# A change to a kernel

A Trainium2 kernel in raw Bass for eight cores. Each change is traced through the code before it is run; then its result is given, and at the end why.

## The inputs

From the reference program:

~~~python
D_MODEL = 1024
BATCH = 2
SEQ = 8192
DEPTH = 2
N_MEM = 256
D_A = D_MODEL // 2
D_B = D_MODEL // 2
A_KERNEL = 31
B_KERNEL = 3
D_EVEN_IN = 2 * D_A + 3 * D_B
CHUNK = 128
C_GROUPS = 8
D_C = D_MODEL
C_GROUP_DIM = D_C // C_GROUPS
XA_HEADS = 4
XA_HEAD_DIM = D_MODEL // XA_HEADS
D_FF = ((8 * D_MODEL // 3 + 255) // 256) * 256
N_EVEN = (DEPTH + 1) // 2
N_ODD = DEPTH // 2
RMS_EPS = 1e-6
LN_EPS = 1e-5
kernel_name = 'hybrid_conv_sgu_memxattn_encoder'
def setup_inputs(seed: int = 0) -> dict:
    key = jax.random.key(seed)
    ks = iter(jax.random.split(key, 40))
    def nrm(shape, scale):
        return jax.random.normal(next(ks), shape, jnp.float32) * scale
    def gain(shape):
        return 1.0 + 0.1 * jax.random.normal(next(ks), shape, jnp.float32)
    D = D_MODEL
    return {
        'x': nrm((BATCH, SEQ, D), 1.0),
        'mem': nrm((BATCH, N_MEM, D), 1.0),
        'g_mix': gain((DEPTH, D)),
        'g_xattn': gain((DEPTH, D)),
        'g_mem': gain((DEPTH, D)),
        'g_ffn': gain((DEPTH, D)),
        'g_final': gain((D,)),
        'ev_w_in': nrm((N_EVEN, D, D_EVEN_IN), D ** -0.5),
        'ev_a_conv_w': nrm((N_EVEN, A_KERNEL, D_A), A_KERNEL ** -0.5),
        'ev_a_conv_b': nrm((N_EVEN, D_A), 0.02),
        'ev_a_ln_g': gain((N_EVEN, D_A)),
        'ev_a_ln_b': nrm((N_EVEN, D_A), 0.02),
        'ev_b_conv_w': nrm((N_EVEN, B_KERNEL, D_B), B_KERNEL ** -0.5),
        'ev_b_conv_b': nrm((N_EVEN, D_B), 0.02),
        'ev_w_out': nrm((N_EVEN, D_A + D_B, D), (D_A + D_B) ** -0.5),
        'od_w_in': nrm((N_ODD, D, 2 * D_C), D ** -0.5),
        'od_c_ln_g': gain((N_ODD, D_C)),
        'od_c_ln_b': nrm((N_ODD, D_C), 0.02),
        'od_w_s': nrm((N_ODD, C_GROUPS, CHUNK, CHUNK), CHUNK ** -0.5),
        'od_b_s': gain((N_ODD, C_GROUPS, CHUNK)),
        'od_w_out': nrm((N_ODD, D_C, D), D_C ** -0.5),
        'xa_w_q': nrm((DEPTH, D, D), D ** -0.5),
        'xa_w_k': nrm((DEPTH, D, D), D ** -0.5),
        'xa_w_v': nrm((DEPTH, D, D), D ** -0.5),
        'xa_w_o': nrm((DEPTH, D, D), D ** -0.5),
        'ffn_w_gate': nrm((DEPTH, D, D_FF), D ** -0.5),
        'ffn_w_up': nrm((DEPTH, D, D_FF), D ** -0.5),
        'ffn_w_down': nrm((DEPTH, D_FF, D), D_FF ** -0.5),
    }
~~~

## The kernel

This version passes the check below. Parts that the changes do not touch are left out, as marked.

~~~python
import numpy as np
import concourse.bass as bass
import concourse.mybir as mybir
from concourse.bass_utils import run_bass_kernel_spmd
F32 = mybir.dt.float32
BF16 = mybir.dt.bfloat16
AF = mybir.ActivationFunctionType
ALU = mybir.AluOpType
NCORES = 8
D = 1024
KC = 8
SEQ = 8192
TCORE = 2048
TH = 1024
NHALF = 2
TT = 512
NTT = TH // TT
HALO = 16
XROWS = TH + 2 * HALO
# ... lines 20 to 27 stand in the diff
SB_LIMIT = 229376
V_GMIX, V_GXA, V_GMEM, V_GFFN, V_GFIN = 0, 16, 32, 48, 64
V_CAB, V_LAG, V_LAB, V_CBW, V_CBB, V_LCG, V_LCB, NV = 72, 104, 136, 168, 180, 184, 192, 200
NPH = 8
CPB = 128 // NPH
NG = 512 // CPB
# ... lines 34 to 45 stand in the diff
    def __init__(self, items):
        self.items = items
        self.i = 0
    def next(self):
        it = self.items[self.i % len(self.items)]
        self.i += 1
        return it
class Prog:
    ENGS = ("pe", "act", "dve", "pool", "sp")
    def __init__(self):
        self.streams = {e: [] for e in self.ENGS}
        self.dma_cnt = {}
        self.final_dma = set()
# ... lines 59 to 64 stand in the diff
                deps[id(s.w)] = s.w
        for s in writes:
            if s.w is not None:
                deps[id(s.w)] = s.w
            for r in s.r.values():
                deps[id(r)] = r
        for s in reads:
            s.r[eng if dma is None else ("dma", id(o))] = o
        for s in writes:
            s.w = o
            s.r = {}
        deps.pop(id(o), None)
        o.deps = []
        for d in deps.values():
            if d.dma is None and dma is None and d.eng == "pe" and eng == "pe":
                continue
            o.deps.append(d)
            if d.dma is None:
                d.need_inc = True
        if dma is not None:
            self.dma_cnt[dma] = self.dma_cnt.get(dma, 0) + 16
            o.dma_val = self.dma_cnt[dma]
        self.streams[eng].append(o)
        return o
# ... lines 89 to 99 left out
    def emit(self, nc, block, esem, dsem):
        def make(name):
            ops = self.streams[name]
            def body(e):
                waited = {}
                for o in ops:
                    need = {}
                    for d in o.deps:
                        if d.dma is not None:
                            key, val, h = ("d", d.dma), d.dma_val, dsem[d.dma]
                        else:
                            key, val, h = ("e", d.eng, d.idx[0]), d.idx[1], esem[(d.eng, d.idx[0])]
                        if need.get(key, (0, None))[0] < val:
                            need[key] = (val, h)
                    for key, (val, h) in need.items():
                        if key[0] == "e":
                            later = [k for k in waited if k[0] == "e" and k[1] == key[1] and k[2] > key[2]]
                            if later:
                                continue
                        if waited.get(key, 0) < val:
                            e.wait_ge(h, val)
                            waited[key] = val
                    ins = o.fn(e)
                    if o.dma is not None:
                        ins.then_inc(dsem[o.dma], 16)
# ... lines 125 to 135 left out
class Buf:
    __slots__ = ("t", "slot", "dma")
    def __init__(self, t, slot, dma=None):
        self.t = t
        self.slot = slot
        self.dma = dma
class Builder:
    def __init__(self):
        self.nc = bass.Bass("TRN2", target_bir_lowering=False)
        self.P = Prog()
        self.off = SB_BASE
        self.bank_i = 0
        self.ws_i = 0
# ... lines 149 to 152 left out
        self.diag_done = False
# ... lines 154 to 156 left out
    def sb(self, name, shape, dtype):
        sz = 4 if dtype == F32 else 2
        n = 1
        for s in shape[1:]:
            n *= s
        off = (self.off + 31) // 32 * 32
        t = self.nc.alloc_sbuf_tensor_at(name, list(shape), dtype, offset=off)
        self.off = off + n * sz
        assert self.off <= SB_LIMIT, (name, self.off)
        return t
    def _declare_dram(self):
        nc = self.nc
        def din(name, shape):
            return nc.dram_tensor(name, list(shape), F32, kind="ExternalInput").ap()
        self.x_in = din("x_in", [NHALF, D, XROWS])
        self.mem = din("mem", [D, NMEM])
        self.vecs = din("vecs", [128, NV])
# ... lines 174 to 179 stand in the diff
        self.ev_w_out = din("ev_w_out", [D, D])
        self.od_w_in = din("od_w_in", [D, 2048])
        self.od_w_out = din("od_w_out", [D, D])
        self.xa_w = {n: din("xa_w_" + n, [2, D, D]) for n in "qkvo"}
        self.ffn_w_gate = din("ffn_w_gate", [2, D, DFF])
        self.ffn_w_up = din("ffn_w_up", [2, D, DFF])
        self.ffn_w_down = din("ffn_w_down", [2, DFF, D])
        self.out = nc.dram_tensor("out", [D, TCORE], F32, kind="ExternalOutput").ap()
# ... lines 188 to 195 stand in the diff
        self.hTh_s = [S(f"hTh{k}") for k in range(KC)]
        self.nTh = self.sb("nTh", [128, KC, 2 * HALO], BF16)
        self.nTh_s = [S(f"nTh{k}") for k in range(KC)]
# ... lines 199 to 204 left out
        self.wt = self.sb("wt", [128, NG * NSH * NPH], BF16)
        self.wt_s = S("wt")
        self.mask = self.sb("mask", [128, CPB], BF16)
        self.mask32 = self.sb("mask32", [128, CPB], F32)
        self.mask_s = S("mask")
# ... lines 210 to 221 stand in the diff
        self.t32 = Ring([Buf(self.sb(f"t32_{i}", [128, TT], F32), S(f"t32_{i}")) for i in range(4)])
        self.memnT = self.sb("memnT", [128, 2, KC, NMEM], BF16)
        self.memnT_s = [S("memnT0"), S("memnT1")]
        self.sgb = self.sb("sgb", [128, 8, 128], F32)
        self.sgb_s = S("sgb")
        self.small = self.sb("small", [128, 16], F32)
        self.small_s = S("small")
        self.epsc = self.sb("epsc", [128, 2], F32)
        self.epsc_s = S("epsc")
        u0 = self.off
        self.mst = self.sb("mst", [128, KC, NMEM], F32)
        self.mst_s = S("mst")
        self.off = u0
        self.yA = self.sb("yA", [128, 4, TH], BF16)
        self.yAp_s = [[S(f"yA{k}_{p}") for p in range(NPH)] for k in range(4)]
        self.yA_s = [[ps, ps] for ps in self.yAp_s]
# ... lines 238 to 264 stand in the diff
        self.y_s = [[S(f"y{k}_{t}") for t in range(NTT)] for k in range(KC)]
        self.v_ln = self.sb("v_ln", [128, 8, D], BF16)
        self.v_ln_s = [S(f"v_ln{c}") for c in range(8)]
        u_end = max(u_end, self.off)
        self.off = u0
        self.vg4 = self.sb("vg4", [128, 4, D], F32)
        self.vg4_s = [S(f"vg4_{c}") for c in range(4)]
        self.off = u0
        self.qT = self.sb("qT", [128, KC, TH], BF16)
        self.qT_s = [[S(f"qT{k}_{t}") for t in range(NTT)] for k in range(KC)]
        self.oT = self.sb("oT", [128, KC, TH], BF16)
        self.oT_s = [[S(f"oT{k}_{t}") for t in range(NTT)] for k in range(KC)]
        self.pT = Ring([Buf(self.sb(f"pT{i}", [128, 2, TT], BF16), S(f"pT{i}")) for i in range(2)])
        self.kT = self.sb("kT", [128, KC, NMEM], BF16)
        self.kT_s = [S(f"kT{m}") for m in range(KC)]
        self.vv = self.sb("vv", [128, 2, D], BF16)
        self.vv_s = [S(f"vv{m}") for m in range(2)]
        u_end = max(u_end, self.off)
        self.off = u0
        self.hid = self.sb("hid", [128, FC, TH], BF16)
        self.hid_s = [[S(f"hid{f}_{t}") for t in range(NTT)] for f in range(FC)]
        u_end = max(u_end, self.off)
        self.off = u_end
        self.union_slot = S("union")
        self.ps = [nc.alloc_psum_tensor(f"ps{i}", [128, TT], F32) for i in range(8)]
        self.ps_s = [S(f"ps{i}") for i in range(8)]
    def bank(self):
        for _ in range(16):
            b = self.bank_i % 8
            self.bank_i += 1
            if b in self.reserved:
                continue
            sl = self.ps_s[b]
            if sl.w is not None and not sl.r:
                continue
            return b
        raise RuntimeError("no free PSUM bank")
    def push(self, key, fn, lag=2):
        self.dq.append((fn, key, self.tickc + lag))
# ... lines 304 to 309 left out
    def want(self, key):
        while any(e[1] == key for e in self.dq):
            self.dq.pop(0)[0]()
# ... lines 313 to 321 left out
    def norm_job(self, key, src_k, src_s, n, gcol, dst_k, dst_s):
        P = self.P
        st = {"b": None, "cnt": 0, "r": None}
        def sq(k):
            if st["b"] is None:
                st["b"] = self.bank()
                self.reserved.add(st["b"])
            b = st["b"]
            ps = self.ps[b]
            first, last = st["cnt"] == 0, st["cnt"] == KC - 1
            st["cnt"] += 1
            q = self.sqr.next()
            P.add("act", lambda e: e.activation(out=q.t[:, 0:n], in_=src_k(k), func=AF.Square),
                  reads=[src_s[k]], writes=[q.slot])
            P.add("pe", lambda e: e.matmul(ps[:, 0:n], lhsT=self.ones[:, :], rhs=q.t[:, 0:n], start=first, stop=last),
                  reads=[q.slot, self.ones_s], writes=[self.ps_s[b]])
# ... lines 338 to 350 left out
        j.key, j.sq, j.rstd, j.scale, j.st = key, sq, rstd, scale, st
# ... lines 352 to 356 left out
    def push_finish(self, j, lag):
        self.push(j.key, j.rstd, lag)
        for k in range(0, KC, 2):
            self.push(j.key, lambda k=k: (j.scale(k), j.scale(k + 1)), lag)
    def main_job(self, h, tt, gcol):
        hb, hs = self.htile(h, tt)
        sl = slice(tt * TT, (tt + 1) * TT)
        return self.norm_job(("n", tt), lambda k: hb[:, k, :], hs, TT,
                             gcol, lambda k: self.nT[:, k, sl], [self.nT_s[k][tt] for k in range(KC)])
    def final_job(self, h, tt):
# ... lines 367 to 373 stand in the diff
        hb, hs = self.htile(h, tt)
        c0 = h * TH + tt * TT
        def piece(k):
            j.scale(k)
            j.scale(k + 1)
            self.P.add("sp", lambda e: e.dma_start(
                out=self.out[k * 128:(k + 2) * 128, c0:c0 + TT].rearrange("(k p) c -> p k c", p=128),
                in_=hb[:, k:k + 2, :]), reads=[hs[k], hs[k + 1]], dma=f"os{k // 2}_{h}{tt}")
            self.P.final_dma.add(f"os{k // 2}_{h}{tt}")
        for k in range(0, KC, 2):
            self.push(j.key, lambda k=k: piece(k), 1)
    def union_switch(self, new_slots):
        pass
    def mm_group(self, b, pairs, n, reads, split=None):
        ps = self.ps[b]
        out = ps[:, 0:n] if split is None else ps[:, 0:n].rearrange("p (a b) -> p a b", a=split)
        np_ = len(pairs)
        def fn(e):
            ins = None
            for i, (l, r) in enumerate(pairs):
                ins = e.matmul(out, lhsT=l, rhs=r, start=(i == 0), stop=(i == np_ - 1))
            return ins
        o = self.P.add("pe", fn, reads=reads, writes=[self.ps_s[b]])
# ... lines 397 to 410 stand in the diff
        if extra_sub is not None:
            self.P.add("dve", lambda e: e.tensor_scalar(out=t.t[:, 0:n], in0=ps[:, 0:n], scalar1=scale, scalar2=eps,
                                                        op0=ALU.mult, op1=ALU.add),
                       reads=[self.ps_s[b]], writes=[t.slot])
# ... lines 415 to 435 left out
    def linear(self, slab, slab_s, mloc, kc, rhs_k, rhs_s, n, split=None):
        b = self.bank()
        pairs = [(slab[:, k, mloc * 128:(mloc + 1) * 128], rhs_k(k)) for k in range(kc)]
        self.mm_group(b, pairs, n, reads=[slab_s] + list(rhs_s), split=split)
        return b
    def tok(self, t):
        return lambda k, tt: t[:, k, tt * TT:(tt + 1) * TT]
    def residual_add(self, b, m, tt, phased=False):
        hb, hs = self.htile(self.h, tt)
        h, ps = hb[:, m, :], self.ps[b][:, :]
        if phased:
            h = h.rearrange("p (m q) -> p m q", q=NPH)
# ... lines 448 to 473 stand in the diff
            block(sl1[0], sl1[1], 1, 512, 1)
        else:
            for s_ in range(D // 128):
# ... lines 477 to 484 stand in the diff
        P.add("sp", lambda e: e.dma_start(out=self.vec[:, :], in_=self.vecs), writes=[self.vec_s], dma="vec")
        P.add("pool", lambda e: e.memset(self.ident[:, :], 0.0), writes=[self.ident_s])
# ... lines 487 to 504 left out
        P = self.P
# ... lines 506 to 510 left out
    def setup_ws(self, half):
        P = self.P
        if half == 0:
            P.add("pool", lambda e: e.dma_start(out=self.w_sT[:, :, :], in_=self.od_w_s), writes=[self.w_sT_s],
                  dma="w_s")
        b2 = self.bank()
        ps2 = self.ps[b2]
        P.add("pe", lambda e: e.matmul(ps2[:, :], lhsT=self.ones[:, :], rhs=self.w_sT[:, half * 4:(half + 1) * 4, :],
                                       start=True, stop=True),
              reads=[self.w_sT_s, self.ones_s], writes=[self.ps_s[b2]])
        for gl in range(4):
            g = half * 4 + gl
            P.add("dve", lambda e, g=g, gl=gl: e.scalar_tensor_tensor(
# ... lines 524 to 538 stand in the diff
            P.add("pool", lambda e, j=j: e.tensor_tensor(
                out=self.diagB[:, j, :, :],
# ... lines 541 to 543 left out
    def setup_mem(self):
        ms = [self.mst_s] * KC
        jobs = [self.norm_job("setup", lambda k: self.mst[:, k, :], ms, NMEM, V_GMEM + l * 8,
# ... lines 547 to 551 left out
        for k in range(KC):
            self.push("setup", lambda k=k: (j0.scale(k), j1.scale_with(j0, k)), 6)
    def x_dma(self, h, tt):
        hb, hs = self.htile(h, tt)
        for k in range(0, KC, 2):
            self.P.add("sp", lambda e, k=k: e.dma_start(
# ... lines 558 to 569 stand in the diff
    def load_halo(self):
        jh = self.norm_job("halo", lambda k: self.hTh[:, k, :], self.hTh_s, 2 * HALO, V_GMIX,
                           lambda k: self.nTh[:, k, :], self.nTh_s)
        for k in range(KC):
            self.push("halo", lambda k=k: jh.sq(k), 1)
        self.push_finish(jh, 1)
    def l0_mixer(self):
        P = self.P
        W = self.ev_w_in
        tiles = [(tt, TT) for tt in range(NTT)] + [(-1, 2 * HALO)]
        def rhs_of(tt):
            if tt >= 0:
                self.want(("n", tt))
                sl = slice(tt * TT, (tt + 1) * TT)
                return (lambda k: self.nT[:, k, sl]), [self.nT_s[k][tt] for k in range(KC)]
            self.want("halo")
# ... lines 586 to 601 stand in the diff
        for tt, n in tiles:
            self.tick_n = 3 if tt == 0 else 2
            for j in range(4):
                rk, rs = rhs_of(tt)
                bv = self.linear(svs[j // 2][0], svs[j // 2][1], j % 2, KC, rk, rs, n)
                bg = self.linear(sgs[j // 2][0], sgs[j // 2][1], j % 2, KC, rk, rs, n)
# ... lines 608 to 616 left out
                for m0, w, i0 in pieces:
                    P.add("dve", lambda e, t=t, bv=bv, j=j, m0=m0, w=w, i0=i0: e.tensor_tensor(
                        out=self.a_ext[:, j, :, m0:m0 + w],
                        in0=self.ps[bv][:, i0:i0 + w * NPH].rearrange("p (m q) -> p q m", q=NPH),
                        in1=t.t[:, i0:i0 + w * NPH].rearrange("p (m q) -> p q m", q=NPH), op=ALU.mult),
                        reads=[self.ps_s[bv], t.slot], writes=[self.a_ext_s[j]])
# ... lines 623 to 637 stand in the diff
                bc = self.linear(sc, sc_s, j, KC, rk, rs, n)
                t = self.t32.next()
                P.add("act", lambda e, t=t, bh=bh, n=n: e.activation(out=t.t[:, 0:n], in_=self.ps[bh][:, 0:n],
                                                                     func=AF.Copy),
                      reads=[self.ps_s[bh]], writes=[t.slot])
                pieces = [(1 + tt * TT, 0, TT)] if tt >= 0 else [(0, HALO - 1, 1), (1 + TH, HALO, 1)]
                for o0, i0, w in pieces:
                    P.add("dve", lambda e, t=t, bc=bc, o0=o0, i0=i0, w=w: e.tensor_tensor(
                        out=self.b_ext[:, j, o0:o0 + w], in0=self.ps[bc][:, i0:i0 + w],
                        in1=t.t[:, i0:i0 + w], op=ALU.mult),
                        reads=[self.ps_s[bc], t.slot], writes=[self.b_ext_s[j]])
        def conv(j):
            for x in range(2):
# ... lines 651 to 668 stand in the diff
                    op=ALU.add), reads=[self.ps_s[b], self.vec_s], writes=[self.ac_s[q]])
                src = self.ac[:, 4 * q:4 * q + 4, :].rearrange("p a b -> p (a b)")
                for i, (ring, f) in enumerate(((self.acb, AF.Copy), (self.sqa, AF.Square))):
                    u = ring.next()
                    P.add("act", lambda e, u=u, f=f, src=src: e.activation(out=u.t[:, :], in_=src, func=f),
                          reads=[self.ac_s[q]], writes=[u.slot])
# ... lines 675 to 690 left out
        mr, rstd = self.rsr.next(), self.rsr.next()
# ... lines 692 to 696 left out
        P.add("dve", lambda e: e.tensor_tensor(out=t2.t[:, 0:ML], in0=mr.t[:, 0:ML], in1=mr.t[:, 0:ML],
                                               op=ALU.mult), reads=[mr.slot], writes=[t2.slot])
        P.add("dve", lambda e: e.scalar_tensor_tensor(out=t1.t[:, 0:ML], in0=t1.t[:, 0:ML], scalar=LN_EPS,
                                                      in1=t2.t[:, 0:ML], op0=ALU.add, op1=ALU.subtract),
              reads=[t1.slot, t2.slot], writes=[t1.slot])
        P.add("act", lambda e: e.activation(out=t2.t[:, 0:ML], in_=t1.t[:, 0:ML], func=AF.Ln),
# ... lines 703 to 714 stand in the diff
                P.add("act", lambda e, g=g: e.activation(
                    out=self.yP[:, g, :], in_=self.ac[:, g, :], func=AF.Silu,
                    scale=self.vec[:, V_LAG + g:V_LAG + g + 1], bias=self.vec[:, V_LAB + g:V_LAB + g + 1]),
                    reads=[self.ac_s[q], self.vec_s], writes=[self.yP_s[q // 2]])
# ... lines 719 to 723 left out
        for tt in range(NTT):
            for j in range(4):
                bcv = self.bank()
                pairs = [(self.diagB[:, j, k, :], self.b_ext[:, j, tt * TT + k:tt * TT + k + TT]) for k in range(3)]
# ... lines 728 to 731 left out
                P.add("act", lambda e, t=t, bcv=bcv, j=j: e.activation(
                    out=t.t[:, :], in_=self.ps[bcv][:, :], func=AF.Identity,
                    bias=self.vec[:, V_CBB + j:V_CBB + j + 1]),
                    reads=[self.ps_s[bcv], self.vec_s], writes=[t.slot])
                P.add("dve", lambda e, t=t, bgb=bgb, j=j, tt=tt: e.tensor_tensor(
                    out=self.ph(self.yB, j, tt), in0=self.ps[bgb][:, :].rearrange("p (m q) -> p q m", q=NPH),
                    in1=t.t[:, :].rearrange("p (m q) -> p q m", q=NPH), op=ALU.mult),
# ... lines 739 to 746 stand in the diff
    def shuffle_in(self, j):
        P = self.P
        for p in range(NPH):
            P.add("sp", lambda e, p=p: e.dma_start(out=self.aD[j][:, p, :, :], in_=self.a_ext[:, j, p, :]),
                  reads=[self.a_ext_s[j]], writes=[self.aD_s[j][p]], dma=f"aw{j}")
        P.add("sp", lambda e: e.dma_start(out=self.aP[:, j * 8:(j + 1) * 8, :],
# ... lines 753 to 755 left out
        P = self.P
# ... lines 757 to 762 left out
    def l1_mixer(self):
        P = self.P
        W = self.od_w_in
# ... lines 766 to 770 left out
        for tt in range(NTT):
            self.want(("n", tt))
            for cc in range(4):
                c = tt * 4 + cc
                for fh in range(2):
                    b = self.bank()
                    slab, ss = sv[fh]
                    pairs = [(self.nT[:, k, c * 128:(c + 1) * 128], slab[:, k, :]) for k in range(KC)]
# ... lines 779 to 782 left out
                st = self.t32.next()
# ... lines 784 to 802 left out
        for tt in range(NTT):
            sl = slice(tt * TT, (tt + 1) * TT)
            for g in range(8):
                slab, ss = su[g // 4]
                bs = self.bank()
                ps = self.ps[bs]
                def fn(e, ps=ps, tt=tt, g=g):
                    ins = None
                    for cc in range(4):
                        c = tt * 4 + cc
                        ins = e.matmul(ps[:, cc * 128:(cc + 1) * 128], lhsT=self.v_ln[:, c, g * 128:(g + 1) * 128],
                                       rhs=self.w_sT[:, g, :], start=True, stop=True)
                    return ins
# ... lines 816 to 824 left out
                P.add("dve", lambda e, t1=t1, ps=ps, g=g: e.scalar_tensor_tensor(
# ... lines 826 to 828 left out
                    in1=self.sgb[:, g, :].unsqueeze(1).to_broadcast([128, 4, 128]),
                    op0=ALU.mult, op1=ALU.add), reads=[self.ps_s[bs], self.sgb_s, self.vec_s], writes=[t1.slot])
# ... lines 831 to 858 stand in the diff
            for tt in range(NTT):
                self.want(("n", tt))
                sl = slice(tt * TT, (tt + 1) * TT)
                for ml in range(4):
                    m = s * 4 + ml
                    b = self.linear(slab, ss, ml, KC, lambda k, sl=sl: self.nT[:, k, sl],
# ... lines 865 to 871 left out
        def stage_a(i):
# ... lines 873 to 875 left out
            for mc in range(2):
                b = self.bank()
                pairs = [(self.kT[:, 2 * hh + hc, mc * 128:(mc + 1) * 128], self.qT[:, 2 * hh + hc, sl])
# ... lines 879 to 884 left out
        def stage_b(i):
# ... lines 886 to 897 left out
            for oc in range(2):
                b = self.bank()
                f0 = (2 * hh + oc) * 128
                pairs = [(self.vv[:, mc, f0:f0 + 128], pT.t[:, mc, :]) for mc in range(2)]
                self.mm_group(b, pairs, TT, reads=[self.vv_s[0], self.vv_s[1], pT.slot])
                P.add("dve", lambda e, b=b, oc=oc: e.tensor_tensor(
                    out=self.oT[:, 2 * hh + oc, sl], in0=self.ps[b][:, :], in1=rs.t[:, :], op=ALU.mult),
                    reads=[self.ps_s[b], rs.slot], writes=[self.oT_s[2 * hh + oc][tt]])
        stage_a(0)
        for i in range(len(its)):
# ... lines 908 to 914 stand in the diff
        for s in range(6):
            cw = min(512, DFF - s * 512)
            sg, sg_s = self.ld(wg, s * 512, cw, KC)
            su, su_s = self.ld(wu, s * 512, cw, KC)
            for tt in range(NTT):
                self.want(("n", tt))
                sl = slice(tt * TT, (tt + 1) * TT)
                for fl in range(cw // 128):
# ... lines 923 to 925 left out
                    bg = self.linear(sg, sg_s, fl, KC, rk, rs, TT)
                    bu = self.linear(su, su_s, fl, KC, rk, rs, TT)
                    t = self.t32.next()
                    P.add("act", lambda e, t=t, bg=bg: e.activation(out=t.t[:, :], in_=self.ps[bg][:, :], func=AF.Silu),
                          reads=[self.ps_s[bg]], writes=[t.slot])
# ... lines 931 to 943 stand in the diff
        for s in old_slots:
            if s.w is not None:
                ws.append(s.w)
# ... lines 947 to 954 stand in the diff
        out = []
        for g in groups:
            if isinstance(g, Slot):
                out.append(g)
            else:
                for x in g:
                    out.extend(self.flat(x))
        return out
    def build(self):
        nc = self.nc
        S_l0 = self.flat(self.a_ext_s, self.b_ext_s, self.yA_s, self.yB_s, self.ac_s, self.aP_s, self.yP_s, self.wm_s,
                         [b.slot for b in self.acb.items], [b.slot for b in self.sqa.items])
# ... lines 967 to 980 stand in the diff
        self.setup_mem()
# ... lines 982 to 1005 stand in the diff
        dma_names = sorted(self.P.dma_cnt.keys())
        from contextlib import ExitStack
        with ExitStack() as st:
            neps = self.P.assign()
            esem = {(e, i): st.enter_context(nc.semaphore(f"s_{e}{i}")) for e in Prog.ENGS for i in range(neps[e])}
            dsem = {n: st.enter_context(nc.semaphore("d_" + n)) for n in dma_names}
# ... lines 1012 to 1022 left out
def _host_inputs(inp):
# ... lines 1024 to 1037 left out
    phased = lambda v: np.tile(np.asarray(v, np.float32).reshape(NG, CPB).T, (NPH, 1))
# ... lines 1039 to 1084 left out
~~~

## The check

Each version is built for the chip and then run in the instruction-level simulator with its race detector on. The run must end, and the outputs must be finite and agree with the reference within bounds. A version can fail by a data race, a semaphore race, a deadlock, NaN or inf, wrong values, a read of memory that it has not written, or a refusal by the build. The simulator fills memory that was never written with NaN and refuses most reads of bytes that still belong to an earlier tile. The race detector takes semaphore waits and drains, with what follows from them, as order. Queue order serves between TensorE's matmuls and transposes, except in the row-tile case below; on another engine it does not order a compute instruction's write after an earlier compute instruction's read, whatever the distance. It also counts as data races, when nothing orders them, two engines on one PSUM bank and 32-partition quadrant, reads included; two matmuls from different row tiles of one tiling mode into one bank and quadrant; and two Pool instructions in which different Q7 cores both read or both write the same 16 partitions, the cores being counted from each operand's start partition. A wait on an engine's compute instruction covers its earlier compute instructions. Most reads of SBUF or PSUM bytes last written under another tensor's name are refused, padding included.

## Change 1, to the kernel above

~~~diff
--- before.py
+++ after.py
@@ -20,8 +20,8 @@
 DFF = 2816
 FC = DFF // 128
 NMEM = 256
-NS = 4
-WSLOT = 4096
+NS = 8
+WSLOT = 2048
 RMS_EPS = 1e-6
 LN_EPS = 1e-5
 SB_BASE = 16512
@@ -34,12 +34,17 @@
 ML = TH // NPH
 ME = ML + 4
 NSH = 5
+NWM = 4
 class Slot:
     __slots__ = ("name", "w", "r")
     def __init__(self, name):
         self.name = name
         self.w = None
         self.r = {}
+def _flat(x):
+    if isinstance(x, Slot):
+        return [x]
+    return [s for y in x for s in _flat(y)]
 class Op:
     __slots__ = ("eng", "fn", "deps", "idx", "need_inc", "dma", "dma_val")
 class Ring:
@@ -59,6 +64,7 @@
     def add(self, eng, fn, reads=(), writes=(), dma=None):
         o = Op()
         o.eng, o.fn, o.dma, o.need_inc, o.idx, o.dma_val = eng, fn, dma, False, None, None
+        reads, writes = _flat(reads), _flat(writes)
         deps = {}
         for s in reads:
             if s.w is not None:
@@ -174,6 +180,7 @@
         self.lnc = din("lnc", [3, D])
         self.convw = din("convw", [128, NG * NSH * NPH])
         self.aD = nc.dram_tensor("aD", [4, 8, NPH, CPB, ME], BF16, kind="Internal").ap()
+        self.wmD = nc.dram_tensor("wmD", [8, 128, 4 * NSH * 128], BF16, kind="Internal").ap()
         self.yD = nc.dram_tensor("yD", [4, 8, NPH, CPB, ML], BF16, kind="Internal").ap()
         self.od_w_s = din("od_w_s", [128, 8, 128])
         self.ev_w_in = din("ev_w_in", [D, 2560])
@@ -188,8 +195,8 @@
     def _alloc(self):
         nc = self.nc
         S = Slot
-        self.hb = [self.sb(f"hT{i}", [128, KC, TT], F32) for i in range(3)]
-        self.hb_s = [[S(f"hT{i}_{k}") for k in range(KC)] for i in range(3)]
+        self.hb = [self.sb(f"hT{i}", [128, KC, TT], F32) for i in range(4)]
+        self.hb_s = [[S(f"hT{i}_{k}") for k in range(KC)] for i in range(4)]
         self.nT = self.sb("nT", [128, KC, TH], BF16)
         self.nT_s = [[S(f"nT{k}_{t}") for t in range(NTT)] for k in range(KC)]
         self.hTh = self.sb("hTh", [128, KC, 2 * HALO], F32)
@@ -210,12 +217,13 @@
         self.Eph = self.sb("Eph", [128, 128], BF16)
         self.Eph_s = S("Eph")
         self.aD_s = [[S(f"aD{j}_{p}") for p in range(NPH)] for j in range(4)]
+        self.wmD_s = [S(f"wmD{i}") for i in range(8)]
         self.yD_s = [S(f"yD{j}") for j in range(4)]
         self.diagB = self.sb("diagB", [128, 4, 3, 128], BF16)
         self.diagB_s = S("diagB")
         self.w_sT = self.sb("w_sT", [128, 8, 128], BF16)
         self.w_sT_s = S("w_sT")
-        self.wbuf = [self.sb(f"wbuf{i}", [128, WSLOT], BF16) for i in range(NS)]
+        self.wbuf = self.sb("wbuf", [128, NS * WSLOT], BF16)
         self.wbuf_s = [S(f"wbuf{i}") for i in range(NS)]
         self.sqr = Ring([Buf(self.sb(f"sq{i}", [128, TT], BF16), S(f"sq{i}")) for i in range(4)])
         self.rsr = Ring([Buf(self.sb(f"rs{i}", [128, TT], F32), S(f"rs{i}")) for i in range(2)])
@@ -238,27 +246,31 @@
         self.off = u0
         self.ac = self.sb("ac", [128, NG, ML], F32)
         self.ac_s = [S(f"ac{q}") for q in range(8)]
-        self.yB = self.sb("yB", [128, 4, TH], BF16)
-        self.yB_s = [[S(f"yB{k}_{t}") for t in range(NTT)] for k in range(4)]
-        a0 = self.off
+        a1 = self.off
+        self.off = a1 - 4 * NPH * ME * 2
         self.a_ext = self.sb("a_ext", [128, 4, NPH, ME], BF16)
         self.a_ext_s = [S(f"a_ext{j}") for j in range(4)]
-        a1 = self.off
-        self.off = a0
-        self.b_ext = self.sb("b_ext", [128, 4, XROWS], BF16)
-        self.b_ext_s = [S(f"b_ext{j}") for j in range(4)]
-        self.off = a1
+        assert self.off == a1
         self.aP = self.sb("aP", [128, NG, ME], BF16)
         self.aP_s = [S(f"aP{j}") for j in range(4)]
         a2 = self.off
         self.off = a1
+        self.yB = self.sb("yB", [128, 4, TH], BF16)
+        self.yB_s = [[S(f"yB{k}_{t}") for t in range(NTT)] for k in range(4)]
+        self.off = a2
+        self.b_ext = self.sb("b_ext", [128, 4, XROWS], BF16)
+        self.b_ext_s = [S(f"b_ext{j}") for j in range(4)]
+        self.acb = Ring([Buf(self.sb(f"acb{i}", [128, TT], BF16), S(f"acb{i}")) for i in range(2)])
+        self.sqa = Ring([Buf(self.sb(f"sqa{i}", [128, TT], BF16), S(f"sqa{i}")) for i in range(2)])
+        w0 = self.off
+        self.wm = [self.sb(f"wm{i}", [128, 4, NSH, 128], BF16) for i in range(NWM)]
+        self.wm_s = [S(f"wm{i}") for i in range(NWM)]
+        a3 = self.off
+        self.off = w0 + 2 * 4 * NSH * 128 * 2
         self.yP = self.sb("yP", [128, NG, ML], BF16)
         self.yP_s = [S(f"yP{j}") for j in range(4)]
-        self.off = a2
-        self.acb = Ring([Buf(self.sb(f"acb{i}", [128, TT], BF16), S(f"acb{i}")) for i in range(4)])
-        self.sqa = Ring([Buf(self.sb(f"sqa{i}", [128, TT], BF16), S(f"sqa{i}")) for i in range(4)])
-        self.wm = [self.sb(f"wm{i}", [128, 8, NSH, 128], BF16) for i in range(2)]
-        self.wm_s = [[S(f"wm{i}_{x}") for x in range(2)] for i in range(2)]
+        assert self.off <= a3
+        self.off = a3
         u_end = self.off
         self.off = u0
         self.y = self.sb("y", [128, KC, TH], BF16)
@@ -367,7 +379,7 @@
         hb, hs = self.htile(h, tt)
         return self.norm_job(("f", tt), lambda k: hb[:, k, :], hs, TT, V_GFIN, lambda k: hb[:, k, :], hs)
     def htile(self, h, tt):
-        i = (2 * h + tt) % 3
+        i = 2 * h + tt
         return self.hb[i], self.hb_s[i]
     def push_final(self, j, h, tt):
         self.push(j.key, j.rstd, 1)
@@ -397,14 +409,17 @@
         self.tick()
         return o
     def ld(self, w2d, c0, cw, kc, after=()):
+        n = 1 if kc * cw <= WSLOT else 2
+        if self.ws_i % n:
+            self.ws_i += 1
         i = self.ws_i % NS
-        self.ws_i += 1
-        assert kc * cw <= WSLOT
-        view = self.wbuf[i][:, 0:kc * cw].rearrange("p (k c) -> p k c", c=cw)
+        self.ws_i += n
+        assert kc * cw <= n * WSLOT
+        view = self.wbuf[:, i * WSLOT:i * WSLOT + kc * cw].rearrange("p (k c) -> p k c", c=cw)
         src = w2d[:, c0:c0 + cw].rearrange("(k p) c -> p k c", p=128)
-        self.P.add("pool", lambda e: e.dma_start(out=view, in_=src), reads=list(after), writes=[self.wbuf_s[i]],
-                   dma=f"w{i}")
-        return view, self.wbuf_s[i]
+        slots = self.wbuf_s[i:i + n]
+        self.P.add("pool", lambda e: e.dma_start(out=view, in_=src), reads=after, writes=slots, dma=f"w{i}")
+        return view, slots
     def rstd_bc(self, b, n, scale, eps, extra_sub=None):
         ps = self.ps[b]
         t = self.t32.next()
@@ -448,26 +463,22 @@
             ps = ps.rearrange("p (q m) -> p m q", q=NPH)
         self.P.add("dve", lambda e: e.tensor_tensor(out=h, in0=h, in1=ps, op=ALU.add),
                    reads=[self.ps_s[b], hs[m]], writes=[hs[m]])
-    def proj_residual(self, w2d, src, src_s, kc, nxt=None, final=False, phased=False):
-        lag = 2 if kc == KC else 1
+    def proj_residual(self, w2d, src, src_s, kc, final=False, phased=False, slabs=None):
         h = self.h
-        jobs = [self.final_job(h, tt) if final else self.main_job(h, tt, nxt) for tt in range(NTT)]
+        jobs = [self.final_job(h, tt) for tt in range(NTT)] if final else None
         def block(slab, ss, s_, cw, tt):
             for ml in range(cw // 128):
                 m = s_ * (cw // 128) + ml
                 b = self.linear(slab, ss, ml, kc, lambda k: src(k, tt),
                                 self.flat([src_s[k][tt] for k in range(kc)]), TT, split=NPH if phased else None)
                 self.residual_add(b, m, tt, phased)
-                j = jobs[tt]
-                self.push(j.key, lambda j=j, m=m: j.sq(m), lag)
-                if m == KC - 1:
-                    if final:
+                if final:
+                    j = jobs[tt]
+                    self.push(j.key, lambda j=j, m=m: j.sq(m), 1)
+                    if m == KC - 1:
                         self.push_final(j, h, tt)
-                    else:
-                        self.push_finish(j, lag)
         if kc == KC:
-            sl0 = self.ld(w2d, 0, 512, kc)
-            sl1 = self.ld(w2d, 512, 512, kc)
+            sl0, sl1 = slabs or [self.ld(w2d, i * 512, 512, kc) for i in range(2)]
             block(sl0[0], sl0[1], 0, 512, 0)
             block(sl1[0], sl1[1], 1, 512, 0)
             block(sl0[0], sl0[1], 0, 512, 1)
@@ -477,8 +488,6 @@
                 slab, ss = self.ld(w2d, s_ * 128, 128, kc)
                 for tt in range(NTT):
                     block(slab, ss, s_, 128, tt)
-                    if not final and s_ == KC - 1 and tt == 0:
-                        self.want(jobs[0].key)
     def setup(self):
         P = self.P
         nc = self.nc
@@ -524,15 +533,22 @@
                 out=self.sgb[:, g, :], in0=ps2[:, gl * 128:(gl + 1) * 128],
                 scalar=self.vec[:, V_LCB + g:V_LCB + g + 1], in1=self.sgb[:, g, :], op0=ALU.mult, op1=ALU.add),
                 reads=[self.ps_s[b2], self.vec_s, self.sgb_s], writes=[self.sgb_s])
-    def build_wm(self, j, x, after=()):
-        i = j % 2
-        for gl in range(x * 4, x * 4 + 4):
-            c0 = (j * 8 + gl) * NSH * NPH
+    def build_wm(self, i):
+        w = self.wm[i % NWM]
+        for gl in range(4):
+            c0 = (i * 4 + gl) * NSH * NPH
             self.P.add("pool", lambda e, gl=gl, c0=c0: e.tensor_tensor(
-                out=self.wm[i][:, gl, :, :].rearrange("p d (q c) -> p (d q) c", c=CPB),
+                out=w[:, gl, :, :].rearrange("p d (q c) -> p (d q) c", c=CPB),
                 in0=self.mask[:, :].unsqueeze(1).to_broadcast([128, NSH * NPH, CPB]),
                 in1=self.wt[:, c0:c0 + NSH * NPH].unsqueeze(2).to_broadcast([128, NSH * NPH, CPB]), op=ALU.mult),
-                reads=[self.mask_s, self.wt_s] + list(after), writes=[self.wm_s[i][x]])
+                reads=[self.mask_s, self.wt_s], writes=[self.wm_s[i % NWM]])
+    def spill_wm(self, i):
+        self.P.add("sp", lambda e: e.dma_start(out=self.wmD[i], in_=self.wm[i % NWM][:, :, :, :].rearrange(
+            "p g d c -> p (g d c)")), reads=[self.wm_s[i % NWM]], writes=[self.wmD_s[i]], dma=f"ws{i}")
+    def load_wm(self, i):
+        self.P.add("sp", lambda e: e.dma_start(out=self.wm[i % NWM][:, :, :, :].rearrange(
+            "p g d c -> p (g d c)"), in_=self.wmD[i]), reads=[self.wmD_s[i]], writes=[self.wm_s[i % NWM]],
+            dma=f"wl{i}")
     def setup_diag(self):
         P = self.P
         for j in range(4):
@@ -558,12 +574,25 @@
                 out=hb[:, k:k + 2, :],
                 in_=self.x_in[h, k * 128:(k + 2) * 128, tt * TT:(tt + 1) * TT].rearrange("(k p) c -> p k c", p=128)),
                 writes=[hs[k], hs[k + 1]], dma=f"x{k // 2}_{h}{tt}")
+    GCOL = {"l0": V_GMIX, "xa0": V_GXA, "ff0": V_GFFN, "l1": V_GMIX + 8, "xa1": V_GXA + 8, "ff1": V_GFFN + 8}
+    ORDER = ["l0", "xa0", "ff0", "l1", "xa1", "ff1"]
+    def next_norms(self):
+        if self.h == 0:
+            name, h = self.phase, 1
+        elif self.phase == "ff1":
+            return
+        else:
+            name, h = self.ORDER[self.ORDER.index(self.phase) + 1], 0
+        for tt in range(NTT):
+            self.load_x(h, tt, self.GCOL[name])
+        if name == "l0":
+            self.load_halo()
     def halo_dma(self, h):
         self.P.add("sp", lambda e: e.dma_start(
             out=self.hTh[:, :, :], in_=self.x_in[h, :, TH:XROWS].rearrange("(k p) c -> p k c", p=128)),
             writes=self.hTh_s, dma="xh")
-    def load_x(self, h, tt):
-        j = self.main_job(h, tt, V_GMIX)
+    def load_x(self, h, tt, gcol=V_GMIX):
+        j = self.main_job(h, tt, gcol)
         for k in range(KC):
             self.push(j.key, lambda k=k: j.sq(k), 1)
         self.push_finish(j, 1)
@@ -586,16 +615,26 @@
             return (lambda k: self.nTh[:, k, :]), self.nTh_s
         sva = self.ld(W, 0, 256, KC)
         sga = self.ld(W, 512, 256, KC)
-        first = not self.diag_done
+        self.phase_fence(self.ac_s + self.flat(self.yA_s), self.a_ext_s)
+        self.phase_fence(self.flat(self.yB_s), self.aP_s)
+        self.phase_fence(self.yP_s, self.wm_s[2:4])
+        first = self.h == 0
         if first:
-            self.diag_done = True
             P.add("pool", lambda e: e.dma_start(out=self.wt[:, :], in_=self.convw), writes=[self.wt_s], dma="wt")
-        self.build_wm(0, 0)
-        self.build_wm(0, 1)
-        svb = self.ld(W, 256, 256, KC, after=[sva[1]] if first else ())
-        sgb_ = self.ld(W, 768, 256, KC, after=[sga[1]] if first else ())
-        self.build_wm(1, 0)
-        self.build_wm(1, 1)
+            self.build_wm(0)
+            self.build_wm(1)
+        svb = self.ld(W, 256, 256, KC)
+        sgb_ = self.ld(W, 768, 256, KC)
+        if first:
+            self.build_wm(2)
+            self.build_wm(3)
+        sh, sh_s = self.ld(W, 1024, 512, KC)
+        sc, sc_s = self.ld(W, 2048, 512, KC)
+        for i in range(NWM):
+            if first:
+                self.spill_wm(i)
+            else:
+                self.load_wm(i)
         if first:
             self.setup_diag()
         svs, sgs = (sva, svb), (sga, sgb_)
@@ -623,15 +662,16 @@
                 if tt < 0:
                     self.shuffle_in(j)
         self.flush(keep="setup")
-        self.phase_fence([self.mst_s], self.ac_s)
-        sh, sh_s = self.ld(W, 1024, 512, KC)
-        sc, sc_s = self.ld(W, 2048, 512, KC)
+        self.phase_fence([self.mst_s] + self.a_ext_s + self.flat(self.yA_s), self.ac_s)
+        if first:
+            self.x_dma(1, 0)
+            self.halo_dma(1)
+            self.x_dma(1, 1)
         sb_, sb_s = self.ld(W, 1536, 512, KC)
         self.tick_n = 2
         lnb = [self.bank() for _ in range(2)]
         self.reserved.update(lnb)
         def bproj(j):
-            self.phase_fence([self.a_ext_s[j]], [self.b_ext_s[j]])
             for tt, n in tiles:
                 rk, rs = rhs_of(tt)
                 bh = self.linear(sh, sh_s, j, KC, rk, rs, n)
@@ -651,18 +691,22 @@
                 q = 2 * j + x
                 b = self.bank()
                 ps = self.ps[b]
-                def fn(e, ps=ps, x=x):
+                def fn(e, ps=ps, x=x, q=q):
                     ins = None
                     for gl in range(4):
                         for d in range(NSH):
                             ins = e.matmul(ps[:, gl * ML:(gl + 1) * ML],
-                                           lhsT=self.wm[j % 2][:, x * 4 + gl, d, :],
+                                           lhsT=self.wm[q % NWM][:, gl, d, :],
                                            rhs=self.aP[:, j * 8 + x * 4 + gl, d:d + ML],
                                            start=(d == 0), stop=(d == NSH - 1))
                     return ins
-                P.add("pe", fn, reads=[self.aP_s[j], self.wm_s[j % 2][x]], writes=[self.ps_s[b]])
-                if j < 2:
-                    self.build_wm(j + 2, x)
+                P.add("pe", fn, reads=[self.aP_s[j], self.wm_s[q % NWM]], writes=[self.ps_s[b]])
+                if q + NWM < 8:
+                    if first:
+                        self.build_wm(q + NWM)
+                        self.spill_wm(q + NWM)
+                    else:
+                        self.load_wm(q + NWM)
                 P.add("dve", lambda e, ps=ps, q=q: e.tensor_tensor(
                     out=self.ac[:, 4 * q:4 * q + 4, :], in0=ps[:, :].rearrange("p (a b) -> p a b", b=ML),
                     in1=self.vec[:, V_CAB + 4 * q:V_CAB + 4 * q + 4].unsqueeze(2).to_broadcast([128, 4, ML]),
@@ -703,12 +747,14 @@
               reads=[t1.slot], writes=[t2.slot])
         P.add("act", lambda e: e.activation(out=rstd.t[:, 0:ML], in_=t2.t[:, 0:ML], func=AF.Exp, scale=-0.5),
               reads=[t2.slot], writes=[rstd.slot])
-        self.phase_fence(self.aP_s, self.yP_s)
+        self.phase_fence(self.wm_s[2:4], self.yP_s)
         self.phase_fence(self.ac_s, self.flat(self.yA_s))
+        self.phase_fence(self.aP_s, self.flat(self.yB_s))
+        wo = [self.ld(self.ev_w_out, i * 512, 512, KC) for i in range(2)]
         def norm(q):
             a = self.ac[:, 4 * q:4 * q + 4, :]
             for st, op in ((mr, ALU.subtract), (rstd, ALU.mult)):
-                P.add("dve", lambda e, st=st, op=op: e.tensor_tensor(
+                P.add("pool" if st is mr else "dve", lambda e, st=st, op=op: e.tensor_tensor(
                     out=a, in0=a, in1=st.t[:, 0:ML].unsqueeze(1).to_broadcast([128, 4, ML]), op=op),
                     reads=[self.ac_s[q], st.slot], writes=[self.ac_s[q]])
             for g in range(4 * q, 4 * q + 4):
@@ -739,8 +785,9 @@
                     reads=[self.ps_s[bgb], t.slot], writes=[self.yB_s[j][tt]])
         self.want("norm")
         self.tick_n = 2
+        self.next_norms()
         self.proj_residual(self.ev_w_out, lambda k, tt: self.ph(self.yA if k < 4 else self.yB, k % 4, tt),
-                           self.yA_s + self.yB_s, KC, nxt=V_GXA, phased=True)
+                           self.yA_s + self.yB_s, KC, phased=True, slabs=wo)
     def ph(self, t, j, tt):
         w = TT // NPH
         return t[:, j, :].rearrange("p (q m) -> p q m", q=NPH)[:, :, tt * w:(tt + 1) * w]
@@ -831,28 +878,30 @@
                 P.add("dve", lambda e, t1=t1, ug=ug, g=g, sl=sl: e.tensor_tensor(
                     out=self.y[:, g, sl], in0=t1.t[:, :], in1=ug.t[:, :], op=ALU.mult),
                     reads=[t1.slot, ug.slot], writes=[self.y_s[g][tt]])
-        self.proj_residual(self.od_w_out, self.tok(self.y), self.y_s, KC, nxt=V_GXA + 8)
+        self.next_norms()
+        self.proj_residual(self.od_w_out, self.tok(self.y), self.y_s, KC)
     def xattn(self, l):
         P = self.P
         sm = self.small
         wk, wv = self.xa_w["k"][l], self.xa_w["v"][l]
-        for s in range(2):
-            slab, ss = self.ld(wk, s * 512, 512, KC)
-            for ml in range(4):
-                m = s * 4 + ml
-                b = self.linear(slab, ss, ml, KC, lambda k: self.memnT[:, l, k, :], [self.memnT_s[l]], NMEM)
-                P.add("act", lambda e, b=b, m=m: e.activation(out=self.kT[:, m, :], in_=self.ps[b][:, 0:NMEM],
-                                                              func=AF.Copy),
-                      reads=[self.ps_s[b]], writes=[self.kT_s[m]])
-        for s in range(2):
-            slab, ss = self.ld(wv, s * 512, 512, KC)
-            for mc in range(2):
-                b = self.bank()
-                pairs = [(self.memnT[:, l, k, mc * 128:(mc + 1) * 128], slab[:, k, :]) for k in range(KC)]
-                self.mm_group(b, pairs, TT, reads=[ss, self.memnT_s[l]])
-                P.add("act", lambda e, b=b, mc=mc, s=s: e.activation(out=self.vv[:, mc, s * 512:(s + 1) * 512],
-                                                                     in_=self.ps[b][:, :], func=AF.Copy),
-                      reads=[self.ps_s[b]], writes=[self.vv_s[mc]])
+        if self.h == 0:
+            for s in range(2):
+                slab, ss = self.ld(wk, s * 512, 512, KC)
+                for ml in range(4):
+                    m = s * 4 + ml
+                    b = self.linear(slab, ss, ml, KC, lambda k: self.memnT[:, l, k, :], [self.memnT_s[l]], NMEM)
+                    P.add("act", lambda e, b=b, m=m: e.activation(out=self.kT[:, m, :], in_=self.ps[b][:, 0:NMEM],
+                                                                  func=AF.Copy),
+                          reads=[self.ps_s[b]], writes=[self.kT_s[m]])
+            for s in range(2):
+                slab, ss = self.ld(wv, s * 512, 512, KC)
+                for mc in range(2):
+                    b = self.bank()
+                    pairs = [(self.memnT[:, l, k, mc * 128:(mc + 1) * 128], slab[:, k, :]) for k in range(KC)]
+                    self.mm_group(b, pairs, TT, reads=[ss, self.memnT_s[l]])
+                    P.add("act", lambda e, b=b, mc=mc, s=s: e.activation(out=self.vv[:, mc, s * 512:(s + 1) * 512],
+                                                                         in_=self.ps[b][:, :], func=AF.Copy),
+                          reads=[self.ps_s[b]], writes=[self.vv_s[mc]])
         wq = self.xa_w["q"][l]
         for s in range(2):
             slab, ss = self.ld(wq, s * 512, 512, KC)
@@ -908,7 +957,8 @@
             if i + 1 < len(its):
                 stage_a(i + 1)
             stage_b(i)
-        self.proj_residual(self.xa_w["o"][l], self.tok(self.oT), self.oT_s, KC, nxt=V_GFFN + l * 8)
+        self.next_norms()
+        self.proj_residual(self.xa_w["o"][l], self.tok(self.oT), self.oT_s, KC)
     def ffn(self, l):
         P = self.P
         wg, wu, wd = self.ffn_w_gate[l], self.ffn_w_up[l], self.ffn_w_down[l]
@@ -931,13 +981,8 @@
                     P.add("dve", lambda e, t=t, bu=bu, f=f, sl=sl: e.tensor_tensor(
                         out=self.hid[:, f, sl], in0=self.ps[bu][:, :], in1=t.t[:, :], op=ALU.mult),
                         reads=[self.ps_s[bu], t.slot], writes=[self.hid_s[f][tt]])
-        if l == 0:
-            self.proj_residual(wd, self.tok(self.hid), self.hid_s, FC, nxt=V_GMIX + 8)
-            return
-        if self.h + 1 < NHALF:
-            self.load_x(self.h + 1, 0)
-            self.load_halo()
-        self.proj_residual(wd, self.tok(self.hid), self.hid_s, FC, final=True)
+        self.next_norms()
+        self.proj_residual(wd, self.tok(self.hid), self.hid_s, FC, final=(l == 1 and self.h == 1))
     def phase_fence(self, old_slots, new_slots):
         ws = []
         rs = {}
@@ -947,8 +992,8 @@
             for k, r in s.r.items():
                 rs[(k, id(r))] = r
         for n in new_slots:
-            for i, w in enumerate(ws):
-                n.r[("fw", i)] = w
+            for w in ws:
+                n.r[("fw", id(w))] = w
             for k, r in rs.items():
                 n.r[("fr",) + k] = r
     def flat(self, *groups):
@@ -967,14 +1012,12 @@
         S_l1 = self.flat(self.v_ln_s, self.vg4_s, self.y_s)
         S_xa = self.flat(self.qT_s, self.oT_s, [b.slot for b in self.pT.items], self.kT_s, self.vv_s)
         S_ff = self.flat(self.hid_s)
-        phases = [("l0", S_l0), ("xa0", S_xa), ("ff0", S_ff), ("l1", S_l1), ("xa1", S_xa), ("ff1", S_ff)]
+        slots = {"l0": S_l0, "xa0": S_xa, "ff0": S_ff, "l1": S_l1, "xa1": S_xa, "ff1": S_ff}
         self.setup()
         self.x_dma(0, 0)
         self.halo_dma(0)
         self.x_dma(0, 1)
         self.setup_dma()
-        self.x_dma(1, 0)
-        self.h = 0
         self.load_x(0, 0)
         self.load_x(0, 1)
         self.load_halo()
@@ -982,24 +1025,25 @@
         for i in range(2):
             self.push("setup", lambda i=i: self.setup_ws(i), 6)
         prev = S_l0
-        for h in range(NHALF):
-            self.h = h
-            for name, slots in phases:
-                if slots is not prev:
-                    self.phase_fence(prev, slots)
-                prev = slots
+        for name in self.ORDER:
+            if name != "l0":
+                self.phase_fence(prev, slots[name])
+            prev = slots[name]
+            for h in range(NHALF):
+                self.phase, self.h = name, h
                 if name == "l0":
-                    if h > 0:
-                        self.push(("n", 1), lambda h=h: self.x_dma(h, 1), 1)
-                        self.load_x(h, 1)
                     self.l0_mixer()
                 elif name == "l1":
                     self.l1_mixer()
                 elif name.startswith("xa"):
                     self.xattn(int(name[2]))
                 else:
-                    if name == "ff1" and h + 1 < NHALF:
-                        self.halo_dma(h + 1)
+                    if name == "ff1" and h == 1:
+                        for tt in range(NTT):
+                            j = self.final_job(0, tt)
+                            for k in range(KC):
+                                self.push(j.key, lambda j=j, k=k: j.sq(k), 0)
+                            self.push_final(j, 0, tt)
                     self.ffn(int(name[2]))
         self.flush()
         assert not self.reserved, self.reserved
~~~

### Trace

1. The diff, in order.
- Constants: NS 4→8, WSLOT 4096→2048, NWM = 4; `_flat` flattens `reads` and `writes` in `add`.
- DRAM scratch wmD; hb goes from 3 to 4 tiles; slots wmD_s; wbuf becomes one tensor.
- Union for l0: a_ext moves into the tail of ac, yB over aP, b_ext after aP, acb and sqa shrink to 2, wm becomes 4 half-size buffers, yP lies over wm[2:4].
- `htile` becomes `2 * h + tt`; `ld` takes 1 or 2 slots; `proj_residual` loses its non-final norm jobs.
- `build_wm(i)`, `spill_wm`, `load_wm`; `next_norms`; `load_x` takes gcol.
- l0_mixer: new fences, order of loads, conv over `q % NWM`, one norm op on Pool, wo loaded early.
- l1, xattn, ffn call `next_norms`; K and V are computed at h == 0 only.
- `phase_fence` keys by id(w); `build` loops phase outside, half inside.

2. Space. hb grows by 8·512·4 = 16384. The old l0 union was ac 16384 + yB 8192 + a_ext 8448 + aP 8448 + acb/sqa 8192 + wm 20480 = 70144; b_ext shared a_ext. The new one is 16384 + aP 8448 + b_ext 8448 + 4096 + 20480 = 57856; hid and xattn need 45056. The net change is +4096, so the total is worth adding. 16512 + hb 65536 + nT 16384 + hTh/nTh 1536 + wt 2560 + masks 96 + Eph 256 + diagB 3072 + w_sT 2048 + wbuf 32768 + sqr 4096 + rsr 4096 + t32 8192 + memnT 8192 + sgb 4096 + small/epsc 96 + union 57856 = 227392. The limit is 229376, so 1984 remain for left-out lines 199-204, which evidently hold vec (200·4 = 800), ones and ident. With ones 256 and ident 256 or 512 it fits. Those lines are not printed, but nothing printed makes it overflow.

3. wbuf. `ld` with kc·cw = 4096 takes n = 2, aligned by `if self.ws_i % n`; with 256 columns it takes 2048 and n = 1; with FC·128 = 2816 it takes 2. i is even when n = 2, so i + 2 ≤ 8 and `slots` covers every byte of the view. The semaphore `w{i}` counts up per DMA; a reuse of slot i waits for the previous readers, which waited for the previous DMA. But a one-slot load on w1 followed by a two-slot load on w0: both slots carry the writer, so readers wait on w0. Covered.

4. hb. `i = 2 * h + tt` gives 0..3, one tile each, so no x tile is overwritten before the last phase. `x_dma(1, 0)` and `x_dma(1, 1)` write hb[2] and hb[3] with no earlier accessor. Their first reads are the Square ops pushed by `next_norms` later, tracked by hs. `halo_dma(1)` rewrites hTh after the `flush`, and hTh_s carries the readers. Closed.

5. Overlays of the new l0 union, with A the aligned base. ac is [A, A+16384). a1 = A+16384. a_ext starts at a1 − 4·8·132·2 = a1 − 8448 = A+7936 and ends at a1, so its assertion holds. yA is [A, A+8192). mst is [A, A + 8·256·4) = [A, A+8192). So a_ext shares [A+7936, A+8192) with yA, and the same 256 bytes with mst: mst[:, 7, 192:256]. In the earlier layout a_ext lay past yB, at A+24576, clear of mst. Question: what orders a_ext's first writes against mst?

6. The fences at the head of l0_mixer are `self.phase_fence(self.ac_s + self.flat(self.yA_s), self.a_ext_s)`, then yB→aP and yP→wm[2:4]. None names mst_s. The only fence with mst_s is `self.phase_fence([self.mst_s] + self.a_ext_s + self.flat(self.yA_s), self.ac_s)`, which comes after the a_ext loop and protects ac only. In the first half ac_s and yA_s hold nothing, so a_ext_s[0] gets no dependency at all.

7. When are mst's accesses issued? The queue is filled in order: n0, n1, halo, then "setup" with lag 6. `want(("n", 0))` pops from the front only while an entry of key n0 remains, so it never reaches the setup entries. The first a_ext write, j = 0, tt = 0, follows two `linear` calls, thus two ticks; setup entries carry lag 6, and 26 entries of n1 and halo stand ahead of them. The body of `tick` is left out, but lag and order both keep the mst Squares later. That DVE op writes `self.a_ext[:, j, :, m0:m0 + w]`; for j = 0, p = 0 the row occupies bytes A+7936 to A+8200, so a 64-column piece (TT/NPH) lands mostly or wholly within mst.

8. Does some chain order it with the DMA that loads mst? mst is filled by a DMA in the setup lines (left out) before setup_mem, with writer mst_s. `add` emits waits only from slot records; the DVE op reads ps_s[bv] and t.slot and writes a_ext_s[0]. Its ancestors, among them the slabs sva and sga, nT, and x DMAs, hold no reader of mst. The Trainium skill states that DMAs sharing an engine or queue are not ordered in completion; the ordering an author has is the completion semaphore. So nothing orders the mst load with the a_ext write: two writes to the same SBUF bytes.

9. Downstream, mst k = 7 is later squared by ACT and scaled, so even with a lucky order those columns hold bf16 pairs of a_ext written under another name. The reads would be refused or the memory norm would be wrong. This comes after the unordered write.

10. Other places, briefly. conv: q = 0..7 uses wm[q % 4]; build or load of q+4 follows the matmul that reads wm[q % 4], and wm_s carries it. At h = 0, spill i+4 follows build i+4; at h = 1 load_wm reads wmD[i] with wmD_s. yP over wm[2:4] is fenced before the norm writes and back at the next l0 start. yB over aP is fenced both ways. ac over a_ext is fenced from a_ext readers, the aD DMAs.

11. The Pool subtract reads ac and mr, both SBUF, which Pool may reach. In `phase_fence`, id(w) keys avoid one fence's entries replacing another's. K and V are kept across halves since l0..ff are phase-outer. No fault there.

12. Forecast: the first a_ext write on DVE overlaps mst's last 256 bytes with no wait on the load of mst. This holds on every schedule and is met before the mst reads, so a data race is expected, with a refused read of mst as the next candidate.

Verdict before the run: it fails with a data race (chance of passing: 5 in 100).

### Result

The version failed with a data race.

~~~text
RaceCondition: Single-core race (core 0)
WRITE(a_ext_77) without proper synchronization with prior op WRITE(mst_74) that updates d_mst to 16, but this WRITE only waited on d_mst >= 0. The prior op is SDMA packets on HWDGE queue of SP (qSPDynamicHW) engines 0,1,2,3,4,5,6,7,8,9,10,11,12,13,14,15 (#10 on engine 0).
Prior Instruction I-15223 :  SP DMACopy out=[dt.float32@mst_74_set:[[2048, 128], [256, 8], [1, 256]]] in=[dt.float32@mem_set:[[256, 128], [32768, 8], [1, 256]]] queue=qSPDynamicHW mode=Copy oob_is_err=True cce_op=AluOpType.bypass single_packet=False ant_dge_precooked=True  update:S[d_mst]+=16
Current Instruction I-12479 : DVE TensorTensor out=[dt.bfloat16@a_ext_77_set+2:[[4224, 128], [132, 8], [1, 64]]] in=[dt.float32@ps1_set:[[512, 128], [1, 8], [8, 64]], dt.float32@t32_1_67_set:[[512, 128], [1, 8], [8, 64]]] op=AluOpType.mult  update:S[s_dve0]++1
~~~

## Trying a fix

Steps 5 to 8 found this: I-12479 is the first `a_ext_77` write, its 64-column pieces reaching bytes of `mst_74`, and it waits for `d_mst` >= 0 while I-15223 raises `d_mst` to 16. A head fence alone would miss the later queued reads.

~~~diff
--- before.py
+++ after.py
@@ -238,7 +238,4 @@
         self.epsc_s = S("epsc")
         u0 = self.off
-        self.mst = self.sb("mst", [128, KC, NMEM], F32)
-        self.mst_s = S("mst")
-        self.off = u0
         self.yA = self.sb("yA", [128, 4, TH], BF16)
         self.yAp_s = [[S(f"yA{k}_{p}") for p in range(NPH)] for k in range(4)]
@@ -258,4 +255,7 @@
         self.yB = self.sb("yB", [128, 4, TH], BF16)
         self.yB_s = [[S(f"yB{k}_{t}") for t in range(NTT)] for k in range(4)]
+        self.off = a2
+        self.mst = self.sb("mst", [128, KC, NMEM], F32)
+        self.mst_s = S("mst")
         self.off = a2
         self.b_ext = self.sb("b_ext", [128, 4, XROWS], BF16)
@@ -663,5 +663,7 @@
                     self.shuffle_in(j)
         self.flush(keep="setup")
-        self.phase_fence([self.mst_s] + self.a_ext_s + self.flat(self.yA_s), self.ac_s)
+        self.want("setup")
+        self.phase_fence([self.mst_s], self.b_ext_s)
+        self.phase_fence(self.a_ext_s + self.flat(self.yA_s), self.ac_s)
         if first:
             self.x_dma(1, 0)
~~~

`mst` needs 8192 bytes and now lies within the 8448 of `b_ext`, clear of `a_ext`, `aP` and `wm`; the union does not grow. `want("setup")` issues every queued read of `mst` before the fence, and `b_ext` is first written after it. Bringing forward any remaining `setup_ws` work keeps its slot records. The remaining risk is a second fault in the new overlays or in the phase-outer order that this race hid; the printed fences look complete. Chance of passing: 84 in 100.

The patched version passed the check.

The run confirms that the version with `mst` under `b_ext` ends with right values; it was not run on a chip. The patch cures the fault: the two buffers no longer share bytes, and the fence orders the new overlay. It gives up no part of the change, though `b_ext` now waits for `mst`'s last uses. No run tested `want("setup")` alone, so its need is unproven. No other printed place has the slip.

## Why change 1 failed

What decides the case is a rule of this kernel's own code: `add` draws waits only from slot records, so two buffers laid over the same bytes under different slots are ordered only where a fence carries the old tenant's slot into the new one's before its first write, or where other slot dependencies already lead from the old tenant's uses to that write.

Before the change `a_ext` lay past `yB`, clear of `mst`, and disjoint addresses protected it.

A chip is exposed too: the overlap is physical, and the Trainium skill's DMA page makes the completion semaphore the ordering an author has.

The trace in hindsight. Steps 5, 6 and 8 decided it: the 256 shared bytes, the fences without `mst_s`, and no chain to the `mst` load. The first run named that pair.

Step 4 is false in "no x tile is overwritten before the last phase": `residual_add` writes `out=h, in0=h` in earlier phases. What holds is that the four tiles are each loaded once.

Step 7 rested partly on the left-out body of `tick`, step 8 on the left-out `mst` load, and step 2 on left-out allocations. The runs settle that the kernel got past the build. Step 9's refused read or wrong memory norm was never reached; in the patched version `mst` shares no byte with `a_ext`. Its pass also agrees with steps 10 and 11, which found no further fault.

To carry over. When buffers inside a hand-laid union are moved, recompute every start and end against all other tenants, including setup-only staging such as `mst`, and check that the old tenant's last queued use is ordered before the new tenant's first write, by a fence issued between them or by a chain of waits that already exists.
